# A change to a kernel

A Trainium2 kernel in Tile. Each change is traced through the code before it is run; then its result is given, and at the end why.

## The inputs

From the reference program:

~~~python
D_MODEL = 1024
BATCH = 1
SEQ = 512
DEPTH = 2
DEC_BATCH = 1
DEC_SEQ = 64
PAST_LEN = 1024
CHUNK = 64
POOL_WIDTH = 512
POOL_GROUPS = 4
POOL_GROUP_WIDTH = POOL_WIDTH // POOL_GROUPS
POOL_WINDOWS = (2, 4, 8, 16)
POOL_STATE = max(POOL_WINDOWS) - 1
N_HEADS = 8
HEAD_DIM = 64
ATTN_WIDTH = N_HEADS * HEAD_DIM
IDX_HEADS = 8
IDX_DIM = 32
TOPK_MAX = 256
QUERY_BLOCK = 128
ROPE_THETA = 10000.0
EPS = 1e-6
IN_SIZES = (POOL_WIDTH, POOL_WIDTH, ATTN_WIDTH, ATTN_WIDTH, ATTN_WIDTH,
            IDX_HEADS * IDX_DIM, IDX_DIM, IDX_HEADS, ATTN_WIDTH, D_MODEL, D_MODEL)
IN_COLS = sum(IN_SIZES)
kernel_name = 'streaming_pool_dsa_hybrid_step'
_drawn_inputs = setup_inputs
def setup_inputs(seed: int = 0) -> dict:
    key = jax.random.key(seed)
    ks = jax.random.split(key, 16)
    f32 = jnp.float32
    return {
        'x_prompt': jax.random.normal(ks[0], (BATCH, SEQ, D_MODEL), f32),
        'x_sample': jax.random.normal(ks[1], (DEC_BATCH, DEC_SEQ, D_MODEL), f32),
        'cache_k': jax.random.normal(ks[2], (DEPTH, DEC_BATCH, PAST_LEN, N_HEADS, HEAD_DIM), f32),
        'cache_v': jax.random.normal(ks[3], (DEPTH, DEC_BATCH, PAST_LEN, N_HEADS, HEAD_DIM), f32),
        'cache_kidx': jax.random.normal(ks[4], (DEPTH, DEC_BATCH, PAST_LEN, IDX_DIM), f32),
        'state_pool': jax.random.normal(ks[5], (DEPTH, DEC_BATCH, POOL_STATE, POOL_WIDTH), f32),
        'norm_g': 1.0 + 0.02 * jax.random.normal(ks[6], (DEPTH, D_MODEL), f32),
        'w_in': jax.random.normal(ks[7], (DEPTH, D_MODEL, IN_COLS), f32) * D_MODEL ** -0.5,
        'w_pool_mix': jax.random.normal(ks[8], (DEPTH, POOL_GROUPS, POOL_GROUP_WIDTH, POOL_GROUP_WIDTH), f32) * POOL_GROUP_WIDTH ** -0.5,
        'pool_scale': 1.0 + 0.02 * jax.random.normal(ks[9], (DEPTH, POOL_WIDTH), f32),
        'w_pool_out': jax.random.normal(ks[10], (DEPTH, POOL_WIDTH, D_MODEL), f32) * POOL_WIDTH ** -0.5,
        'w_attn_out': jax.random.normal(ks[11], (DEPTH, ATTN_WIDTH, D_MODEL), f32) * ATTN_WIDTH ** -0.5,
        'w_o': jax.random.normal(ks[12], (DEPTH, D_MODEL, D_MODEL), f32) * D_MODEL ** -0.5,
        'final_norm_g': 1.0 + 0.02 * jax.random.normal(ks[13], (D_MODEL,), f32),
    }
def setup_inputs(seed=0):
    import zlib
    import numpy as np
    out = dict(_drawn_inputs(seed))
    spreads = {}
    factors = {'pool_scale': 6.945,
     'final_norm_g': 7.502,
     'cache_k': 3.334,
     'cache_v': 2.703,
     'cache_kidx': 3.03}
    for name, (base, spread) in spreads.items():
        noise = np.random.default_rng([zlib.crc32(name.encode()), seed]).standard_normal(out[name].shape)
        drawn = base * np.exp(spread * noise) if base else spread * noise
        out[name] = __import__('jax').numpy.asarray(drawn.astype(out[name].dtype))
    for name, factor in factors.items():
        out[name] = (out[name] * factor).astype(out[name].dtype)
    return out
~~~

## The kernel

This version passes the check below. Parts that the changes do not touch are left out, as marked.

~~~python
from contextlib import ExitStack
import numpy as np
import concourse.bass as bass
import concourse.tile as tile
from concourse import mybir
from concourse._compat import with_exitstack
from concourse.masks import make_identity
F32 = mybir.dt.float32
F32R = mybir.dt.float32r
AF = mybir.ActivationFunctionType
OP = mybir.AluOpType
P = 128
D = 1024
TP = 512
TS = 64
T = TP + TS
HT = T // 2
DEPTH = 2
PAST = 1024
NS = PAST + TS
NSH = NS // 2
NH = 8
HD = 64
ID = 32
WIN = (2, 4, 8, 16)
PST = 15
EPS = 1e-6
KP = 128
KS_SEL = 256
NEG_OUT = -3.0e38
NEG_SEL = -3.4e38
NEG_CUT = -3.2e38
NEG_MASK = -1.0e30
SHUF = list(range(16, 32)) + list(range(16))
PTW = 13 * P
NPROB = 8
NTMP = 8
NQ = 18
ROOM = 1.0
EPS_T = 0.15
MARGIN = 0.7
UNITS = 4
ORDER = [(n, i) for n in ("u", "z") for i in range(4)]
for _m in range(4):
    ORDER += [("gp", 2 * _m), ("gp", 2 * _m + 1), ("po", _m)]
for _m in range(4):
    ORDER += [("k", _m), ("q", _m), ("v", _m)]
ORDER += [("za", i) for i in range(4)] + [("ga", i) for i in range(8)]
class Plan:
    DVE_2X = ("tensor_scalar", "tensor_copy")
    def __init__(self):
        self.free = dict.fromkeys(("pe", "act", "dve", "pool", "dma"), 0.0)
        self.there = {}
        self.todo = []
        self.last = {}
        self.rings = {}
        self.func = None
    @property
    def now(self):
        return self.free["pe"]
    @staticmethod
    def span(ap):
        dims = ap.ap
        step, n = dims[0]
        p, lo = divmod(ap.offset, step) if step else (0, ap.offset)
        hi = lo
        for s, k in dims[1:]:
            if s < 0:
                lo += s * (k - 1)
            else:
                hi += s * (k - 1)
        return p, p + n, lo, hi + 1
    def ready(self, ap, eng=None):
        p0, p1, lo, hi = self.span(ap)
        return max((t + (0.0 if by == eng == "pe" else late) for a, b, c, d, t, by, late in self.there.get(ap.tensor.name, ())
                    if a < p1 and p0 < b and c < hi and lo < d), default=0.0)
    def wrote(self, ap, t, by=None, late=0.0):
        r = self.span(ap)
        had = self.there.setdefault(ap.tensor.name, [])
        had[:] = [x for x in had if not (r[0] <= x[0] and x[1] <= r[1] and r[2] <= x[2] and x[3] <= r[3])]
        had.append(r + (t, by, late))
    def cost(self, eng, op, out, ins, func):
        n = 1
        for k in out.shape[1:]:
            n *= k
        from_psum = any(x.space == bass.MemoryType.PSUM for x in ins)
        if eng == "pe":
            rows = max(n, 4 if op == "transpose" else 1)
            if op == "transpose":
                return 0.107 * n / P
            return max(n / 2400.0, 0.03) if ins[0].dtype == F32R else 4 * max(n, 64) / 2400.0
        if eng == "act":
            t = 0.07 + 0.84e-3 * n
            if func is not None and func not in (AF.Copy, AF.Square, AF.Relu) and func != self.func:
                self.func = func
                t += 1.3
            return t
        if eng == "dve":
            if op in ("max", "tensor_reduce"):
                n = 1
                for k in ins[0].shape[1:]:
                    n *= k
            return 0.08 + (0.53e-3 if op in self.DVE_2X and not from_psum else 1.04e-3) * n
        if eng == "pool":
            return 0.14 + (2.13e-3 if op == "tensor_tensor" else 0.75e-3) * n
        return 0.5
    def run(self, eng, op, args, kw):
        outs, ins = [], []
        named = dict(kw)
        pos = list(args)
        for key in ("out", "accum_out"):
            if named.get(key) is not None:
                outs.append(named.pop(key))
        if "out" not in kw and pos:
            outs.insert(0, pos.pop(0))
        func = None
        for x in pos + list(named.values()):
            if hasattr(x, "tensor"):
                ins.append(x)
            elif isinstance(x, AF):
                func = x
        start = max([self.free[eng]] + [self.ready(x, eng) for x in ins] + [self.ready(x, eng) for x in outs])
        end = start + self.cost(eng, op, outs[0], ins, func)
        self.free[eng] = end
        late = 0.12
        if eng == "dma":
            n = 1
            for k in outs[0].shape[1:]:
                n *= k
            late = 2.0 + 4 * outs[0].shape[0] * n / 180e3
        for x in outs:
            self.wrote(x, end, eng, late)
        for x in outs + ins:
            self.last[x.tensor.name] = end
    def slot(self, tag, n, tile_):
        ring = self.rings.setdefault(tag, [])
        if len(ring) == n:
            self.wrote(tile_, self.last.get(ring.pop(0), 0.0))
        ring.append(tile_.tensor.name)
        return tile_
    def need(self, eng, *aps, room=None):
        now, e = self.now, self.free[eng]
        if room is not None and e - now > room:
            return False
        t = max([self.ready(x, eng) for x in aps], default=0.0)
        return t <= (now - MARGIN if eng == "pe" else max(e, now) + EPS_T)
    def start(self, gen, rank=1):
        item = [rank, len(self.todo), gen, None]
        self.todo.append(item)
        self.todo.sort(key=lambda x: x[0])
        self.step(item)
        return item
    def step(self, item):
        try:
            item[3] = next(item[2])
        except StopIteration:
            if item in self.todo:
                self.todo.remove(item)
    def pump(self):
        on = True
        while on:
            on = False
            for item in list(self.todo):
                if item[3]():
                    self.step(item)
                    on = True
                    break
    def finish(self, *items):
        while any(x in self.todo for x in items):
            self.pump()
            if any(x in self.todo for x in items):
                self.free["pe"] += 0.1
class Engine:
    def __init__(self, plan, name, engine):
        self.plan, self.name, self.engine = plan, name, engine
    def __getattr__(self, op):
        f = getattr(self.engine, op)
        def call(*args, **kw):
            self.plan.run(self.name, op, args, kw)
            return f(*args, **kw)
        return call
@with_exitstack
def encoder_step(ctx: ExitStack, tc: tile.TileContext, a: dict):
    nc = tc.nc
    plan = Plan()
    pe, act, dve, pool, dma = (Engine(plan, n, e) for n, e in (
        ("pe", nc.tensor), ("act", nc.scalar), ("dve", nc.vector), ("pool", nc.gpsimd), ("dma", nc.sync)))
    need, start = plan.need, plan.start
    one = ctx.enter_context(tc.tile_pool(name="one", bufs=1))
    rot = ctx.enter_context(tc.tile_pool(name="rot", bufs=1))
    psum = ctx.enter_context(tc.tile_pool(name="psum", bufs=1, space=bass.MemoryType.PSUM))
    dram = ctx.enter_context(tc.tile_pool(name="dram", bufs=1, space=bass.MemoryType.DRAM))
    ctx.enter_context(tc.manual_schedule())
    def fix(name, shape, dtype=F32):
        return one.tile(shape, dtype, name=name)
    def tmp(n=T, dtype=F32):
        return rot.tile([P, 608], dtype, name="tmp", tag="tmp", bufs=NTMP)[:, :n]
    def quart(dtype=F32):
        return rot.tile([P, 2 * T], dtype, name="quart", tag="quart", bufs=NQ)
    def big(dtype=F32R):
        return rot.tile([P, 3584], dtype, name="big", tag="big", bufs=2)
    def prob():
        return rot.tile([P, 512], F32, name="prob", tag="prob", bufs=NPROB)
    def ps_mm():
        return plan.slot("mm", 2, psum.tile([P, 2, 512], F32, name="mm", tag="mm", bufs=2))
    def ps_s():
        return plan.slot("sm", 4, psum.tile([P, 512], F32, name="sm", tag="sm", bufs=4))
    def halves(x):
        return x.rearrange("p (a b) -> p a b", a=2)
    def when(cond, fn, rank=1):
        def go():
            yield cond
            fn()
        return start(go(), rank)
# ... lines 215 to 218 left out
    state = {"load": 0, "split": 0, "next": 0}
    def load_to(n):
        while state["load"] < min(n, len(pieces)):
            i = state["load"]
            l, j = pieces[i]
            raw_of[i] = rot.tile([P, 1024], F32, name="raw", tag="raw", bufs=3)
            dma.dma_start(raw_of[i], a["w"][l, j])
            state["load"] += 1
    def split_to(n):
        while state["split"] < min(n, len(pieces)):
            i = state["split"]
            load_to(i + 1)
            x = raw_of.pop(i)
            w = rot.tile([P, 2, 1024], F32R, name="whl", tag="whl", bufs=3)
            act.copy(w[:, 0], x)
            pool.tensor_tensor(w[:, 1], x, w[:, 0].bitcast(F32), op=OP.subtract)
            split_of[i] = w
            state["split"] += 1
    def weights():
        i = state["next"]
        state["next"] += 1
        split_to(i + 1)
        load_to(i + 4)
        w = split_of.pop(i)
        return w, i
    def split(h, lo, src, engine_l=None):
        act.copy(h, src)
        (engine_l or pool).tensor_tensor(lo, src, h.bitcast(F32), op=OP.subtract)
    ident = fix("ident", [P, P])
    make_identity(nc, ident)
    ones = fix("ones", [P, 1])
    dve.memset(ones, 1.0)
    scratch = fix("scratch", [P, 1])
    def preload(func):
        act.activation(scratch, ones, func)
    preload(AF.Sqrt)
    gains = fix("gains", [P, DEPTH + 1, 8])
    pscale = fix("pscale", [P, DEPTH, 4])
    icnt = fix("icnt", [P, 4, PST])
    spool = fix("spool", [P, DEPTH, 4, PST])
    def small_consts():
        dma.dma_start(pscale, a["pool_scale"])
        dma.dma_start(icnt, a["icnt"])
        dma.dma_start(spool, a["state"])
    mask0 = fix("mask0", [P, P])
    dve.memset(mask0, 0.0)
# ... lines 265 to 276 left out
    pool.memset(kiw.bitcast(F32), 0.0)
    Rt = fix("Rt", [P, T])
    Ct = fix("Ct", [P, T])
    St = fix("St", [P, T])
    rcol = fix("rcol", [P, 5, 4])
    wcol = fix("wcol", [P, 4, 8])
    tau = fix("tau", [P, 8])
    stat = fix("stat", [P, 2, 64])
    n_stat = [0]
    def stats():
        i = n_stat[0] % 16
        n_stat[0] += 1
        return stat[:, 0, 4 * i:4 * i + 4]
    qs_d = [[[dram.tile([P, T - P], F32, name=f"qs_{l}_{i}_{b}") for b in range(2)] for i in range(2)] for l in range(DEPTH)]
    x1 = [dram.tile([P, T], F32, name=f"x1_{m}") for m in range(8)]
    mp_d = [[dram.tile([P, T], F32, name=f"mp_{l}_{m}") for m in range(8)] for l in range(DEPTH)]
    def product(ps, w, xh, xl, nk, off=0):
        for k in range(nk):
            c = slice(off + k * P, off + (k + 1) * P)
            wh, wl = w[:, 0, c], w[:, 1, c]
            for s in range(2):
                cols = slice(s * HT, (s + 1) * HT)
                h, lo = xh[k // 2][:, (k % 2) * T:(k % 2 + 1) * T][:, cols], xl[k // 2][:, (k % 2) * T:(k % 2 + 1) * T][:, cols]
                o = ps[:, s, :HT]
                pe.matmul(o, lhsT=wh, rhs=h, start=k == 0, stop=False)
                pe.matmul(o, lhsT=wh, rhs=lo, start=False, stop=False)
                pe.matmul(o, lhsT=wl, rhs=h, start=False, stop=k == nk - 1)
            plan.pump()
    def block(xh, xl, nk=8):
        w, i = weights()
        split_to(i + 3)
        ps = ps_mm()
        product(ps, w, xh, xl, nk)
        return ps
    class Entry:
        def __init__(self, l):
            self.l = l
            self.h = [quart(F32R) for _ in range(4)] if l < DEPTH else None
            self.lo = [quart(F32R) for _ in range(4)] if l < DEPTH else None
            self.acc = rot.tile([P, T], F32, name="acc", tag="acc", bufs=1)
        def add(self, k, x):
            c = slice((k % 2) * T, (k % 2 + 1) * T)
            g = gains[:, self.l, k:k + 1]
            if self.h is not None:
                h = self.h[k // 2][:, c]
                act.activation(h, x, AF.Copy, scale=g)
                dve.scalar_tensor_tensor(self.lo[k // 2][:, c], x, g, h.bitcast(F32), op0=OP.mult, op1=OP.subtract)
            if k == 0:
                act.activation(self.acc, x, AF.Square)
            else:
                sq = tmp()
                act.activation(sq, x, AF.Square)
                (dve if k % 2 else pool).tensor_tensor(self.acc, sq, self.acc, op=OP.add)
        def added(self, k, x):
            c = slice((k % 2) * T, (k % 2 + 1) * T)
            g = gains[:, self.l, k:k + 1]
            yield lambda: need("act", x)
            if self.h is not None:
                h = self.h[k // 2][:, c]
                act.activation(h, x, AF.Copy, scale=g)
            sq = tmp() if k else self.acc
            act.activation(sq, x, AF.Square)
            if self.h is not None:
                yield lambda: need("dve", h)
                dve.scalar_tensor_tensor(self.lo[k // 2][:, c], x, g, h.bitcast(F32), op0=OP.mult, op1=OP.subtract)
            if k:
                eng = "dve" if k % 2 else "pool"
                yield lambda: need(eng, sq, self.acc)
                (dve if k % 2 else pool).tensor_tensor(self.acc, sq, self.acc, op=OP.add)
        def norm_a(self):
            ps = ps_s()
            for j in range(5):
                t0 = min(j * P, T - P)
                pe.matmul(ps[:, j:j + 1], lhsT=self.acc[:, t0:t0 + P], rhs=ones, start=True, stop=True)
            ms, r, u = rcol[:, :, 0], rcol[:, :, 1], rcol[:, :, 2]
            dve.tensor_scalar(ms, ps[:, 0:5], 1.0 / D, EPS, op0=OP.mult, op1=OP.add)
            act.activation(u, ms, AF.Sqrt)
            dve.reciprocal(r, u)
            dve.tensor_tensor(u, r, r, op=OP.mult)
            dve.tensor_tensor(u, u, ms, op=OP.mult)
            dve.tensor_scalar(u, u, -0.5, 1.5, op0=OP.mult, op1=OP.add)
            dve.tensor_tensor(r, r, u, op=OP.mult)
        def norm_b(self):
            ps, ps2 = ps_s(), ps_s()
            for j in range(5):
                pe.transpose((ps[:, j * P:(j + 1) * P] if j < 4 else ps2[:, :P]), rcol[:, j, 1:2].to_broadcast([P, P]), ident)
            act.copy(Rt[:, :TP], ps)
            dve.tensor_copy(Rt[:, TP:], ps2[:, P - TS:P])
    def prepare_ki(l):
        rk = rot.tile([P, 1024], F32, name="raw", tag="raw", bufs=3)
        rki = rk[:, :320].rearrange("p (k c) -> p k c", k=8)
        dma.dma_start(rk[:, :320], a["w_ki"][l])
        def ki_split():
            act.copy(kiw[:, :, 0:40], rki)
            pool.tensor_tensor(kiw[:, :, 64:104], rki, kiw[:, :, 0:40].bitcast(F32), op=OP.subtract)
        return ki_split
    def layer(l, x):
        xh, xl = x.h, x.lo
        def table(name):
            t = tmp()
            dma.dma_start(t, a["rope"][name])
            return t
        load_to(state["next"] + 2)
        ci_raw, si_raw = table(0), table(1)
        rc = quart()[:, :PAST]
        dma.dma_start(rc, a["c_kidx"][l])
        wm = quart()
        dma.dma_start(wm[:, :512], a["w_mix"][l])
        ps_k = ps_mm()
        for k in range(8):
            c = (k % 2) * T
            for s in range(2):
                cols = slice(c + s * HT, c + (s + 1) * HT)
                pe.matmul(ps_k[:, s, :HT], lhsT=kiw[:, k], rhs=xh[k // 2][:, cols], start=k == 0, stop=False)
                pe.matmul(ps_k[:, s, :HT], lhsT=kiw[:, k], rhs=xl[k // 2][:, cols], start=False, stop=k == 7)
        kt = tmp()
        act.copy(halves(kt[0:40]), ps_k[64:104, :, :HT])
        kr = tmp()
        dve.tensor_tensor(halves(kr[0:40]), ps_k[0:40, :, :HT], halves(kt[0:40]), op=OP.add)
        x.norm_a()
        ps_q0 = block(xh, xl)
        x.norm_b()
        CI, SI = tmp(), tmp()
        dve.tensor_tensor(CI, ci_raw, Rt, op=OP.mult)
        dve.tensor_tensor(SI, si_raw, Rt, op=OP.mult)
        QS = big()
        QSv = QS.rearrange("p (h t) -> p h t", h=8)
        done = set()
        def rope(ps, out, C, S):
            sh = tmp()
            dve.stream_shuffle(halves(sh), ps, SHUF)
            dve.tensor_tensor(halves(out), ps, halves(C), op=OP.mult)
            return sh
        def qi_out(b, ps):
            qr = tmp()
            sh = rope(ps[:, :, :HT], qr, CI, SI)
            h, lo = tmp(dtype=F32R), tmp(dtype=F32R)
            dve.tensor_tensor(sh, sh, SI, op=OP.mult)
            dve.tensor_tensor(qr, qr, sh, op=OP.add)
            def go():
                yield lambda: need("act", qr)
                act.copy(h, qr)
                yield lambda: need("dve", h)
                dve.tensor_tensor(lo, qr, h.bitcast(F32), op=OP.subtract)
                for i, s in enumerate((h, lo)):
                    yield lambda: need("dma", s)
                    dma.dma_start(qs_d[l][i][b], s[:, P:T].bitcast(F32))
                for i in range(4):
                    src = qs_d[l][i % 2][b]
                    yield lambda: need("dma", src)
                    dma.dma_start(QSv[32 * i:32 * i + 32, 4 * b:4 * b + 4, :].bitcast(F32),
                                  src.rearrange("(m r) t -> r m t", m=4))
                done.add(("qi", b))
            start(go(), 0)
        qi_out(0, ps_q0)
        ko = tmp()
        sh = tmp()
        KS = quart(F32R)[:, :T]
        dve.stream_shuffle(sh[0:32], kr[0:32], SHUF)
        dve.tensor_tensor(kr[32:40], kr[32:40], Rt[32:40], op=OP.mult)
        pool.tensor_tensor(sh[0:32], sh[0:32], SI[0:32], op=OP.mult)
        pool.tensor_tensor(ko[0:32], kr[0:32], CI[0:32], op=OP.mult)
        pool.tensor_tensor(ko[0:32], ko[0:32], sh[0:32], op=OP.add)
        KC = quart(F32R)[:, :PAST]
        wmx = quart(F32R)
        def ki_stack():
            yield lambda: need("act", ko[0:32])
            act.copy(KS[0:32], ko[0:32])
            act.copy(KS[32:64], ko[0:32])
            yield lambda: need("pool", KS[0:64])
            for r in (64, 96):
                pool.tensor_tensor(KS[r:r + 32], ko[0:32], KS[0:32].bitcast(F32), op=OP.subtract)
            dma.dma_start(a["o_kidx"][l], ko[0:32])
            yield lambda: need("pe", kr[32:40])
            ps = ps_s()
            for j in range(4):
                t0 = P * j if j else T - P
                pe.matmul(ps[:, 8 * j:8 * j + 8], lhsT=kr[32:40, t0:t0 + P], rhs=ident[32:40, 32:40], start=True, stop=True)
            dve.tensor_scalar(wcol[:, 1:4], ps[:, 8:32].rearrange("p (j h) -> p j h", j=3), 8 ** -0.5, None, op0=OP.mult)
            dve.tensor_scalar(wcol[0:64, 0, 0:4], ps[64:128, 0:8:2], 8 ** -0.5, None, op0=OP.mult)
            dve.tensor_scalar(wcol[64:128, 0, 0:4], ps[64:128, 1:8:2], 8 ** -0.5, None, op0=OP.mult)
            yield lambda: need("act", rc, room=1.0)
            act.copy(KC, rc)
            yield lambda: need("dve", KC, room=1.0)
            dve.tensor_tensor(KC[64:128], rc[64:128], KC[64:128].bitcast(F32), op=OP.subtract)
            done.add("ki")
            yield lambda: need("act", wm, room=1.0)
            act.copy(wmx[:, 0:512], wm[:, :512])
            yield lambda: need("pool", wmx, room=1.0)
            pool.tensor_tensor(wmx[:, 512:1024], wm[:, :512], wmx[:, 0:512].bitcast(F32), op=OP.subtract)
            done.add("wm")
        start(ki_stack(), 1)
        ps_q1 = block(xh, xl)
        qi_out(1, ps_q1)
        macc = quart()
        sacc = quart()
        smask = sacc
        def room(*aps):
            return lambda: need("dve", *aps, room=ROOM)
        def score_room(*aps):
            return lambda: need("pe", *aps) and need("dve", room=ROOM) and need("act", room=ROOM)
        def select():
            mv = {1: macc[:, 0:256], 2: macc[:, 256:640], 3: macc[:, 640:1152]}
# ... lines 480 to 483 left out
            for j in (1, 2, 3):
                n = P * (j + 1)
                acc = mv[j]
                for h in range(8):
                    yield score_room(QS, KS, wcol)
                    ps = ps_s()
                    pe.matmul(ps[:, :n], lhsT=QSv[:, h, (j - 1) * P:j * P], rhs=KS[:, :n], start=True, stop=True)
                    r = prob()
                    act.activation(r[:, :n], ps[:, :n], AF.Relu, scale=ID ** -0.5)
                    w = wcol[:, j, h:h + 1]
                    if h == 0:
                        dve.tensor_scalar(acc, r[:, :n], w, 0.0, op0=OP.mult, op1=OP.add)
                    else:
                        dve.scalar_tensor_tensor(acc, r[:, :n], w, acc, op0=OP.mult, op1=OP.add)
                dve.memset(acc[0:64, n - 64:n], NEG_OUT)
            yield from top((1, mv[1]), (2, mv[2]), (3, mv[3]))
            for hp in range(4):
                for c0, n in ((0, 512), (512, 512), (PAST, TS)):
                    yield score_room(QSs, KC)
                    ps = ps_s()
                    rhs = KC[:, c0:c0 + n] if c0 < PAST else KS[:, TP:]
                    pe.matmul(ps[:, :n], lhsT=QSs[:, hp * P:(hp + 1) * P], rhs=rhs, start=True, stop=True)
                    r = prob()
                    act.activation(r[:, :n], ps[:, :n], AF.Relu, scale=ID ** -0.5)
                    acc = sacc[:, c0:c0 + n]
                    w = wcol[:, 0, hp:hp + 1]
                    if hp == 0:
                        dve.tensor_scalar(acc, r[:, :n], w, 0.0, op0=OP.mult, op1=OP.add)
                    else:
                        dve.scalar_tensor_tensor(acc, r[:, :n], w, acc, op0=OP.mult, op1=OP.add)
            sw = quart()
            yield lambda: need("act", sacc, room=1.0)
# ... lines 516 to 576 left out
        pst = rot.tile([P, 4, 2, PST], F32, name="pst", tag="pst", bufs=1)
        pooled = {}
        def u_job(g):
# ... lines 580 to 586 left out
            W = 2 * PST + T
            n = W - PST
            def go():
                yield lambda: need("pool", ux)
                pool.tensor_copy(pst[:, g, 0], ux[:, TP:TP + PST])
                pool.tensor_copy(pst[:, g, 1], ux[:, W - PST:W])
                s, lo = ux, 0
                sums = [tmp(608) for _ in range(2 if g else 1)]
                for i in range(g + 1):
                    d = 1 << i
                    t = sums[i % 2]
                    yield room(s)
                    dve.tensor_tensor(t[:, lo + d:W], s[:, lo + d:W], s[:, lo:W - d], op=OP.add)
                    s, lo = t, lo + d
                pl = tmp(608)
                yield room()
                dve.scalar_tensor_tensor(pl[:, :n], s[:, PST:W], 1.0 / WIN[g], ux[:, PST:W], op0=OP.mult, op1=OP.subtract)
                dve.tensor_tensor(pl[:, 0:PST], s[:, PST:2 * PST], icnt[:, g], op=OP.mult)
                dve.tensor_tensor(pl[:, 0:PST], pl[:, 0:PST], ux[:, PST:2 * PST], op=OP.subtract)
                ph = quart(F32R)
                yield lambda: need("act", pl)
                act.copy(ph[:, :TP], pl[:, :TP])
                act.copy(ph[:, TP:T], pl[:, TP + PST:n])
                yield lambda: need("pool", ph[:, :T])
                pool.tensor_tensor(ph[:, T:T + TP], pl[:, :TP], ph[:, :TP].bitcast(F32), op=OP.subtract)
                pool.tensor_tensor(ph[:, T + TP:], pl[:, TP + PST:n], ph[:, TP:T].bitcast(F32), op=OP.subtract)
                pooled[g] = ph
                if len(pooled) == 4:
                    dma.dma_start(a["o_pool"][l], pst)
# ... lines 616 to 623 left out
            def go():
                sg = tmp()
                yield lambda: need("act", zt)
                act.activation(sg, zt, AF.Sigmoid)
                yield lambda: need("pool", sg)
                pool.tensor_tensor(sg, sg, zt, op=OP.mult)
                yield lambda: g in pooled and "wm" in done and need("pe", pooled[g], wmx) and need("dve", sg, room=ROOM)
                ph = pooled.pop(g)
                wh, wl = wmx[:, g * P:(g + 1) * P], wmx[:, 512 + g * P:512 + (g + 1) * P]
                av = tmp()
                for s in range(2):
                    ps = ps_s()
                    cols = slice(s * HT, (s + 1) * HT)
                    h, lo = ph[:, :T][:, cols], ph[:, T:][:, cols]
                    pe.matmul(ps[:, :HT], lhsT=wh, rhs=h, start=True, stop=False)
                    pe.matmul(ps[:, :HT], lhsT=wh, rhs=lo, start=False, stop=False)
                    pe.matmul(ps[:, :HT], lhsT=wl, rhs=h, start=False, stop=True)
                    dve.scalar_tensor_tensor(av[:, cols], ps[:, :HT], pscale[:, l, g:g + 1], sg[:, cols], op0=OP.mult, op1=OP.mult)
                c = slice((g % 2) * T, (g % 2 + 1) * T)
                yield lambda: need("act", av)
                act.copy(ah[g // 2][:, c], av)
                yield lambda: need("pool", ah[g // 2][:, c])
                pool.tensor_tensor(al[g // 2][:, c], av, ah[g // 2][:, c].bitcast(F32), op=OP.subtract)
# ... lines 647 to 652 left out
            def go():
                yield lambda: need("act", zt)
                act.activation(zt, zt, AF.Sigmoid)
# ... lines 656 to 658 left out
        def gp_job(m):
            sgs[m] = sigmoid_gate()
        def po_job(m2):
# ... lines 662 to 665 left out
            for i in range(2):
# ... lines 667 to 669 left out
                act.copy(halves(pb), ps[:, :, :HT])
                def go(pb=pb, sg=sgs.pop(2 * m2 + i), m=2 * m2 + i):
                    yield lambda: need("pool", pb, sg)
                    pool.tensor_tensor(pb, pb, sg, op=OP.mult)
                    yield lambda: need("dma", pb)
                    dma.dma_start(mp_d[l][m], pb)
                start(go(), 2)
        def head_tables():
            for raw, t in zip((table(2), table(3)), (Ct, St)):
                yield lambda: need("pool", raw)
                pool.tensor_tensor(t, raw, Rt, op=OP.mult)
# ... lines 681 to 688 left out
            def go():
                yield lambda: need("pool", sh)
                pool.tensor_tensor(sh, sh, St, op=OP.mult)
                pool.tensor_tensor(kr, kr, sh, op=OP.add)
                yield lambda: need("act", kr)
                for e in range(2):
                    r = slice(64 * e, 64 * e + 64)
                    act.copy(kq[r, e * TP:(e + 1) * TP], kr[r, :TP])
                act.copy(kss[:, 0, p], kr[:, TP:])
                dma.dma_start(a["o_k"][l, p], kr)
                for e in range(2):
                    r = slice(64 * e, 64 * e + 64)
                    h = kq[r, e * TP:(e + 1) * TP]
                    yield lambda: need("pool", h)
                    pool.tensor_tensor(kq[64 - 64 * e:128 - 64 * e, e * TP:(e + 1) * TP], kr[r, :TP], h.bitcast(F32), op=OP.subtract)
                pool.tensor_tensor(kss[:, 1, p], kr[:, TP:], kss[:, 0, p].bitcast(F32), op=OP.subtract)
                kv[p] = kq[:, :2 * TP]
# ... lines 706 to 710 left out
            def go():
                yield lambda: need("dve", sh)
                dve.tensor_tensor(sh, sh, St, op=OP.mult)
                dve.tensor_tensor(qr, qr, sh, op=OP.add)
                yield lambda: p < 2 or logits_of.get(p - 2, 0) == 8
                for e in range(2):
                    r = slice(64 * e, 64 * e + 64)
                    yield lambda: need("act", qr)
                    act.copy(qz[p % 2][0][r, e], qr[r, :TP])
                    act.copy(qzs[r, 0, p, e], qr[r, TP:])
                    act.copy(qz[p % 2][0][64 - 64 * e:128 - 64 * e, e], qr[r, :TP])
                    yield lambda: need("dve", qz[p % 2][0][r, e], qzs[r, 0, p, e])
                    dve.tensor_tensor(qz[p % 2][1][r, e], qr[r, :TP], qz[p % 2][0][r, e].bitcast(F32), op=OP.subtract)
                    dve.tensor_tensor(qzs[r, 1, p, e], qr[r, TP:], qzs[r, 0, p, e].bitcast(F32), op=OP.subtract)
                q_there.add(p)
# ... lines 726 to 732 left out
            def go():
                yield lambda: need("pe", vt) and need("act", room=1.0)
                pv = ps_s()
                for j in range(4):
                    pe.transpose(pv[:, j * P:(j + 1) * P], vt[:, j * P:(j + 1) * P], ident)
                pv2 = ps_s()
                pe.transpose(pv2[:, :P], vt[:, T - P:T], ident)
                for j in range(5):
                    act.activation(vf[:, j * P:(j + 1) * P], pv[:, j * P:(j + 1) * P] if j < 4 else pv2[:, :P], AF.Copy,
                                   scale=rcol[:, j, 1:2])
                src = vf[:, :TP].rearrange("p (b e d) -> p b e d", b=4, e=2)
                vv = vq[:, :1024].rearrange("p (b e s d) -> p b e s d", b=4, e=2, s=2)
                yield lambda: need("act", vf, room=1.0)
                act.copy(vv[:, :, :, 0], src)
                act.copy(vss[64:128, 0, p], vf[64:128, TP:TP + P])
                dma.dma_start(a["o_v"][l, p], vf[:, :TP + P])
                yield lambda: need("pool", vq)
                pool.tensor_tensor(vv[:, :, :, 1], src, vv[:, :, :, 0].bitcast(F32), op=OP.subtract)
                pool.tensor_tensor(vss[64:128, 1, p], vf[64:128, TP:TP + P], vss[64:128, 0, p].bitcast(F32), op=OP.subtract)
                vv_of[p] = vq
                v_there.add(p)
# ... lines 754 to 820 left out
        def sample():
            lms, sts = {}, {}
            def part(p, name):
                raw = rot.tile([P, 1024], F32, name="raw", tag="raw", bufs=3)
# ... lines 825 to 910 left out
        outs = []
# ... lines 912 to 949 left out
        mh = [quart(F32R) for _ in range(4)]
        ml = [quart(F32R) for _ in range(4)]
        mps = {}
        def merged(m):
            if m < 8:
                mps[m] = tmp()
                dma.dma_start(mps[m], mp_d[l][m])
        merged(0)
        last = []
        for m2 in range(4):
            w, n = weights()
            split_to(n + 3)
            for i in range(2):
                m = 2 * m2 + i
                merged(m + 1)
                if i == 0:
                    act.activation(gr[m2], gr[m2], AF.Sigmoid)
                ps = ps_mm()
                product(ps, w, oh, ol, 4, off=512 * i)
                c = slice(i * T, (i + 1) * T)
                zt = gr[m2][:, c]
                dve.tensor_tensor(halves(zt), ps[:, :, :HT], halves(zt), op=OP.mult)
                dve.tensor_tensor(zt, zt, mps.pop(m), op=OP.add)
                def go(m2=m2, c=c, zt=zt):
                    yield lambda: need("act", zt)
                    act.copy(mh[m2][:, c], zt)
                    yield lambda: need("dve", mh[m2][:, c])
                    dve.tensor_tensor(ml[m2][:, c], zt, mh[m2][:, c].bitcast(F32), op=OP.subtract)
                last.append(start(go(), 1))
        plan.finish(*last)
        del oh, ol
        preload(AF.Sqrt)
        nxt = Entry(l + 1)
        xs = {}
        def residual(m):
            if m < 8:
                xs[m] = tmp()
                dma.dma_start(xs[m], a["x"][m] if l == 0 else x1[m])
        residual(0)
        yo = []
        last = []
        for m in range(8):
            residual(m + 1)
            if m == 3 and l + 1 < DEPTH:
                ki_split = prepare_ki(l + 1)
            ps = block(mh, ml)
            if m == 3 and l + 1 < DEPTH:
                ki_split()
            r = xs.pop(m)
            if l + 1 < DEPTH:
                xn = r
            else:
                if m % 2 == 0:
                    yo.append(quart())
                xn = yo[-1][:, (m % 2) * T:(m % 2 + 1) * T]
            dve.tensor_tensor(halves(xn), ps[:, :, :HT], halves(r), op=OP.add)
            def go(m=m, xn=xn):
                if l + 1 < DEPTH:
                    dma.dma_start(x1[m], xn)
                yield from nxt.added(m, xn)
            last.append(start(go(), 1))
        plan.finish(*last)
        return nxt, yo
    x = Entry(0)
    xt = {}
    for k in range(8):
        xt[k] = tmp()
        dma.dma_start(xt[k], a["x"][k])
        if k == 0:
            dma.dma_start(gains, a["gains"])
            ki_split = prepare_ki(0)
        if k == 1:
            ki_split()
        if k in (3, 6):
            load_to(1 + (k == 6))
        x.add(k, xt.pop(k))
        if k == 6:
            split_to(1)
    small_consts()
    for l in range(DEPTH):
        x, yo = layer(l, x)
    x.norm_a()
    x.norm_b()
    for k in range(8):
        t = yo[k // 2][:, (k % 2) * T:(k % 2 + 1) * T]
        g = gains[:, DEPTH, k:k + 1]
        dve.scalar_tensor_tensor(t, t, g, Rt, op0=OP.mult, op1=OP.mult)
        dma.dma_start(a["o_y"][k], t)
HEAD_ORDER = [h * 16 + s * 32 + i for h in range(2) for s in range(2) for i in range(16)]
def _pieces():
    at = dict(zip(("u", "z", "q", "k", "v", "qi", "ki", "wi", "za", "gp", "ga"),
                  np.cumsum([0, 512, 512, 512, 512, 512, 256, 32, 8, 512, 1024]).tolist()))
    cols = lambda n, b: at[n] + P * b + np.arange(P)
    heads = lambda n, p: at[n] + np.concatenate([(2 * p + e) * HD + np.array(HEAD_ORDER) for e in range(2)])
    win = lambda c: ("w_in", c)
    seq = [win(cols("qi", b)) for b in range(2)]
    for n, i in ORDER:
        seq.append(("w_pool_out", i) if n == "po" else win((heads if n in "kq" else cols)(n, i)))
    seq += [("w_attn_out", m) for m in range(4)]
    seq += [("w_o", m) for m in range(8)]
    return seq, at
def _shapes_only():
    pos = np.concatenate([np.arange(TP), PAST + np.arange(TS)]).astype(np.float32)
    out = np.empty((4, P, T), np.float32)
    for n, d in ((0, ID), (2, HD)):
        inv = (10000.0 ** (-np.arange(0, d, 2, dtype=np.float32) / np.float32(d)).astype(np.float64)).astype(np.float32)
        ang = (pos[None, :] * inv[:, None]).astype(np.float32).astype(np.float64)
        r = np.arange(P)
        f = (r % 32) % 16 + (16 * ((r % 64) // 32) if d == HD else 0)
        sign = np.where(r % 32 < 16, -1.0, 1.0)[:, None]
        out[n] = np.cos(ang)[f].astype(np.float32)
        out[n + 1] = (sign * np.sin(ang)[f]).astype(np.float32)
    icnt = np.empty((P, 4, PST), np.float32)
    for g, w in enumerate(WIN):
        icnt[:, g] = (1.0 / np.minimum(np.arange(PST) + 1, w)).astype(np.float32)
    return out, icnt
_OUT_SHAPES = {
    "o_y": (8, P, T), "o_k": (DEPTH, 4, P, T), "o_v": (DEPTH, 4, P, 5 * P), "o_kidx": (DEPTH, ID, T),
    "o_pool": (DEPTH, P, 4, 2, PST),
}
def kernel(**inputs):
# ... lines 1071 to 1073 left out
    seq, at = _pieces()
# ... lines 1075 to 1078 left out
    rows = lambda w: w.reshape(-1, P, w.shape[1]).transpose(1, 0, 2)
    w = np.empty((DEPTH, len(seq), P, 1024), np.float32)
    for l in range(DEPTH):
        for j, (name, what) in enumerate(seq):
# ... lines 1083 to 1100 left out
    arrays["c_kidx"] = c(np.tile(inp["cache_kidx"][:, 0].transpose(0, 2, 1), (1, 4, 1)))
# ... lines 1102 to 1105 left out
    for n, v in arrays.items():
        v = c(v)
        feeds[f"in_{n}_dram"] = v
        args[n] = nc.dram_tensor(f"in_{n}_dram", v.shape, F32, kind="ExternalInput").ap()
    for n, shape in _OUT_SHAPES.items():
        args[n] = nc.dram_tensor(f"out_{n}_dram", shape, F32, kind="ExternalOutput").ap()
# ... lines 1112 to 1123 left out
    parts = lambda t, s: c(t[:, s][:, None])
# ... lines 1125 to 1128 left out
~~~

## The check

Each version is built for the chip and then run in the instruction-level simulator with its race detector on. The run must end, and the outputs must be finite and agree with the reference within bounds. A version can fail by a data race, a semaphore race, a deadlock, NaN or inf, wrong values, a read of memory that it has not written, or a refusal by the build. The simulator fills memory that was never written with NaN and refuses most reads of bytes that still belong to an earlier tile. Tile gives a tile its slot at its first write; tiles of one tag take their slots in the order in which the code first writes them, while other ready work may be reordered; a deadlock over slots is found when the kernel is built.

## Change 1, to the kernel above

~~~diff
--- before.py
+++ after.py
@@ -40,6 +40,10 @@
 EPS_T = 0.15
 MARGIN = 0.7
 UNITS = 4
+FIRST_DVE = (3, 5, 7)
+NORM_B = 3
+CUT = 320
+END_POOL = ((3,), (3,))
 ORDER = [(n, i) for n in ("u", "z") for i in range(4)]
 for _m in range(4):
     ORDER += [("gp", 2 * _m), ("gp", 2 * _m + 1), ("po", _m)]
@@ -290,17 +294,19 @@
     qs_d = [[[dram.tile([P, T - P], F32, name=f"qs_{l}_{i}_{b}") for b in range(2)] for i in range(2)] for l in range(DEPTH)]
     x1 = [dram.tile([P, T], F32, name=f"x1_{m}") for m in range(8)]
     mp_d = [[dram.tile([P, T], F32, name=f"mp_{l}_{m}") for m in range(8)] for l in range(DEPTH)]
+    def step(ps, w, xh, xl, k, nk, off=0, parts=((0, 0, HT), (1, HT, T))):
+        c = slice(off + k * P, off + (k + 1) * P)
+        wh, wl = w[:, 0, c], w[:, 1, c]
+        for s, t0, t1 in parts:
+            cols = slice((k % 2) * T + t0, (k % 2) * T + t1)
+            h, lo = xh[k // 2][:, cols], xl[k // 2][:, cols]
+            o = ps[:, s, :t1 - t0]
+            pe.matmul(o, lhsT=wh, rhs=h, start=k == 0, stop=False)
+            pe.matmul(o, lhsT=wh, rhs=lo, start=False, stop=False)
+            pe.matmul(o, lhsT=wl, rhs=h, start=False, stop=k == nk - 1)
     def product(ps, w, xh, xl, nk, off=0):
         for k in range(nk):
-            c = slice(off + k * P, off + (k + 1) * P)
-            wh, wl = w[:, 0, c], w[:, 1, c]
-            for s in range(2):
-                cols = slice(s * HT, (s + 1) * HT)
-                h, lo = xh[k // 2][:, (k % 2) * T:(k % 2 + 1) * T][:, cols], xl[k // 2][:, (k % 2) * T:(k % 2 + 1) * T][:, cols]
-                o = ps[:, s, :HT]
-                pe.matmul(o, lhsT=wh, rhs=h, start=k == 0, stop=False)
-                pe.matmul(o, lhsT=wh, rhs=lo, start=False, stop=False)
-                pe.matmul(o, lhsT=wl, rhs=h, start=False, stop=k == nk - 1)
+            step(ps, w, xh, xl, k, nk, off)
             plan.pump()
     def block(xh, xl, nk=8):
         w, i = weights()
@@ -314,19 +320,6 @@
             self.h = [quart(F32R) for _ in range(4)] if l < DEPTH else None
             self.lo = [quart(F32R) for _ in range(4)] if l < DEPTH else None
             self.acc = rot.tile([P, T], F32, name="acc", tag="acc", bufs=1)
-        def add(self, k, x):
-            c = slice((k % 2) * T, (k % 2 + 1) * T)
-            g = gains[:, self.l, k:k + 1]
-            if self.h is not None:
-                h = self.h[k // 2][:, c]
-                act.activation(h, x, AF.Copy, scale=g)
-                dve.scalar_tensor_tensor(self.lo[k // 2][:, c], x, g, h.bitcast(F32), op0=OP.mult, op1=OP.subtract)
-            if k == 0:
-                act.activation(self.acc, x, AF.Square)
-            else:
-                sq = tmp()
-                act.activation(sq, x, AF.Square)
-                (dve if k % 2 else pool).tensor_tensor(self.acc, sq, self.acc, op=OP.add)
         def added(self, k, x):
             c = slice((k % 2) * T, (k % 2 + 1) * T)
             g = gains[:, self.l, k:k + 1]
@@ -336,20 +329,35 @@
                 act.activation(h, x, AF.Copy, scale=g)
             sq = tmp() if k else self.acc
             act.activation(sq, x, AF.Square)
-            if self.h is not None:
+            if self.h is None:
+                act.activation(x, x, AF.Copy, scale=g)
+            else:
                 yield lambda: need("dve", h)
                 dve.scalar_tensor_tensor(self.lo[k // 2][:, c], x, g, h.bitcast(F32), op0=OP.mult, op1=OP.subtract)
             if k:
                 eng = "dve" if k % 2 else "pool"
                 yield lambda: need(eng, sq, self.acc)
                 (dve if k % 2 else pool).tensor_tensor(self.acc, sq, self.acc, op=OP.add)
-        def norm_a(self):
+        def first(self, k, x):
+            c = slice((k % 2) * T, (k % 2 + 1) * T)
+            g = gains[:, self.l, k:k + 1]
+            h = self.h[k // 2][:, c]
+            if k % 2:
+                dve.tensor_scalar(h, x, g, None, op0=OP.mult)
+            else:
+                act.activation(h, x, AF.Copy, scale=g)
+            dve.scalar_tensor_tensor(self.lo[k // 2][:, c], x, g, h.bitcast(F32), op0=OP.mult, op1=OP.subtract)
+            sq = tmp() if k else self.acc
+            act.activation(sq, x, AF.Square)
+            if k:
+                (dve if k in FIRST_DVE else pool).tensor_tensor(self.acc, sq, self.acc, op=OP.add)
+        def norm_a(self, starts=(0, P, 2 * P, 3 * P, T - P)):
+            n = len(starts)
             ps = ps_s()
-            for j in range(5):
-                t0 = min(j * P, T - P)
+            for j, t0 in enumerate(starts):
                 pe.matmul(ps[:, j:j + 1], lhsT=self.acc[:, t0:t0 + P], rhs=ones, start=True, stop=True)
-            ms, r, u = rcol[:, :, 0], rcol[:, :, 1], rcol[:, :, 2]
-            dve.tensor_scalar(ms, ps[:, 0:5], 1.0 / D, EPS, op0=OP.mult, op1=OP.add)
+            ms, r, u = rcol[:, :n, 0], rcol[:, :n, 1], rcol[:, :n, 2]
+            dve.tensor_scalar(ms, ps[:, :n], 1.0 / D, EPS, op0=OP.mult, op1=OP.add)
             act.activation(u, ms, AF.Sqrt)
             dve.reciprocal(r, u)
             dve.tensor_tensor(u, r, r, op=OP.mult)
@@ -370,35 +378,50 @@
             act.copy(kiw[:, :, 0:40], rki)
             pool.tensor_tensor(kiw[:, :, 64:104], rki, kiw[:, :, 0:40].bitcast(F32), op=OP.subtract)
         return ki_split
-    def layer(l, x):
+    def layer(l, x, arrive):
         xh, xl = x.h, x.lo
         def table(name):
             t = tmp()
             dma.dma_start(t, a["rope"][name])
             return t
-        load_to(state["next"] + 2)
+        w, n = weights()
+        if l:
+            split_to(n + 3)
         ci_raw, si_raw = table(0), table(1)
         rc = quart()[:, :PAST]
         dma.dma_start(rc, a["c_kidx"][l])
         wm = quart()
         dma.dma_start(wm[:, :512], a["w_mix"][l])
-        ps_k = ps_mm()
+        ps_k, ps_q0 = ps_mm(), ps_mm()
         for k in range(8):
+            if k == 7:
+                plan.finish(*x.coming)
+            arrive(k)
             c = (k % 2) * T
             for s in range(2):
                 cols = slice(c + s * HT, c + (s + 1) * HT)
                 pe.matmul(ps_k[:, s, :HT], lhsT=kiw[:, k], rhs=xh[k // 2][:, cols], start=k == 0, stop=False)
                 pe.matmul(ps_k[:, s, :HT], lhsT=kiw[:, k], rhs=xl[k // 2][:, cols], start=False, stop=k == 7)
+            step(ps_q0, w, xh, xl, k, 8)
+            plan.pump()
         kt = tmp()
         act.copy(halves(kt[0:40]), ps_k[64:104, :, :HT])
         kr = tmp()
         dve.tensor_tensor(halves(kr[0:40]), ps_k[0:40, :, :HT], halves(kt[0:40]), op=OP.add)
         x.norm_a()
-        ps_q0 = block(xh, xl)
-        x.norm_b()
-        CI, SI = tmp(), tmp()
-        dve.tensor_tensor(CI, ci_raw, Rt, op=OP.mult)
-        dve.tensor_tensor(SI, si_raw, Rt, op=OP.mult)
+        if l == 0:
+            small_consts()
+        w, n = weights()
+        split_to(n + 3)
+        ps_q1 = ps_mm()
+        for k in range(8):
+            step(ps_q1, w, xh, xl, k, 8)
+            plan.pump()
+            if k == NORM_B:
+                x.norm_b()
+                CI, SI = tmp(), tmp()
+                dve.tensor_tensor(CI, ci_raw, Rt, op=OP.mult)
+                dve.tensor_tensor(SI, si_raw, Rt, op=OP.mult)
         QS = big()
         QSv = QS.rearrange("p (h t) -> p h t", h=8)
         done = set()
@@ -466,7 +489,6 @@
             pool.tensor_tensor(wmx[:, 512:1024], wm[:, :512], wmx[:, 0:512].bitcast(F32), op=OP.subtract)
             done.add("wm")
         start(ki_stack(), 1)
-        ps_q1 = block(xh, xl)
         qi_out(1, ps_q1)
         macc = quart()
         sacc = quart()
@@ -992,49 +1014,84 @@
             residual(m + 1)
             if m == 3 and l + 1 < DEPTH:
                 ki_split = prepare_ki(l + 1)
+            if l + 1 == DEPTH and m % 2 == 0:
+                yo.append(quart())
+            if l + 1 == DEPTH and m == 7:
+                break
             ps = block(mh, ml)
             if m == 3 and l + 1 < DEPTH:
                 ki_split()
             r = xs.pop(m)
-            if l + 1 < DEPTH:
-                xn = r
-            else:
-                if m % 2 == 0:
-                    yo.append(quart())
-                xn = yo[-1][:, (m % 2) * T:(m % 2 + 1) * T]
+            xn = r if l + 1 < DEPTH else yo[-1][:, (m % 2) * T:(m % 2 + 1) * T]
             dve.tensor_tensor(halves(xn), ps[:, :, :HT], halves(r), op=OP.add)
             def go(m=m, xn=xn):
                 if l + 1 < DEPTH:
                     dma.dma_start(x1[m], xn)
                 yield from nxt.added(m, xn)
             last.append(start(go(), 1))
-        plan.finish(*last)
-        return nxt, yo
+        nxt.coming = last
+        if l + 1 < DEPTH:
+            return nxt
+        def ending(s, t0, t1, ps, starts):
+            n = t1 - t0
+            xn = yo[-1][:, T + t0:T + t1]
+            dve.tensor_tensor(xn, ps[:, s, :n], xs[7][:, t0:t1], op=OP.add)
+            sq = tmp()[:, :n]
+            yield lambda: need("act", xn)
+            act.activation(sq, xn, AF.Square)
+            act.activation(xn, xn, AF.Copy, scale=gains[:, DEPTH, 7:8])
+            yield lambda: need("dve", sq)
+            dve.tensor_tensor(nxt.acc[:, t0:t1], sq, nxt.acc[:, t0:t1], op=OP.add)
+            yield lambda: need("pe", nxt.acc[:, t0:t1])
+            nxt.norm_a(starts)
+            yield lambda: need("pe", rcol)
+            po = ps_s()
+            for j in range(len(starts)):
+                pe.transpose(po[:, j * P:(j + 1) * P], rcol[:, j, 1:2].to_broadcast([P, P]), ident)
+            act.copy(Rt[:, t0:t0 + 2 * P], po[:, :2 * P])
+            if len(starts) > 2:
+                act.copy(Rt[:, t0 + 2 * P:t1], po[:, 5 * P - n:3 * P])
+            R = Rt[:, t0:t1].unsqueeze(1).to_broadcast([P, 2, n])
+            for q in range(4):
+                eng = "pool" if q in END_POOL[s] else "dve"
+                y = halves(yo[q])[:, :, t0:t1]
+                yield lambda: need(eng, Rt)
+                (pool if eng == "pool" else dve).tensor_tensor(y, y, R, op=OP.mult)
+                yield lambda: need("dma", y)
+                dma.dma_start(a["o_y"][2 * q:2 * q + 2, :, t0:t1].rearrange("b p t -> p b t"), y)
+        w, n = weights()
+        ps = ps_mm()
+        ends = []
+        for s, t0, t1, starts in ((0, 0, CUT, (0, P, CUT - P)), (1, CUT, T, (CUT, T - P))):
+            for k in range(8):
+                step(ps, w, mh, ml, k, 8, parts=((s, t0, t1),))
+                plan.pump()
+            if s == 0:
+                plan.finish(*last)
+            ends.append(start(ending(s, t0, t1, ps, starts), s))
+        plan.finish(*ends)
     x = Entry(0)
-    xt = {}
+    x.coming = []
+    xt = []
+    ki_split = None
     for k in range(8):
-        xt[k] = tmp()
-        dma.dma_start(xt[k], a["x"][k])
+        if k % 2 == 0:
+            xt.append(quart())
+        dma.dma_start(xt[-1][:, (k % 2) * T:(k % 2 + 1) * T], a["x"][k])
         if k == 0:
             dma.dma_start(gains, a["gains"])
             ki_split = prepare_ki(0)
         if k == 1:
+            load_to(1)
+    def arrive(k):
+        x.first(k, xt[k // 2][:, (k % 2) * T:(k % 2 + 1) * T])
+        if k == 0:
             ki_split()
-        if k in (3, 6):
-            load_to(1 + (k == 6))
-        x.add(k, xt.pop(k))
-        if k == 6:
+        if k == 2:
             split_to(1)
-    small_consts()
-    for l in range(DEPTH):
-        x, yo = layer(l, x)
-    x.norm_a()
-    x.norm_b()
-    for k in range(8):
-        t = yo[k // 2][:, (k % 2) * T:(k % 2 + 1) * T]
-        g = gains[:, DEPTH, k:k + 1]
-        dve.scalar_tensor_tensor(t, t, g, Rt, op0=OP.mult, op1=OP.mult)
-        dma.dma_start(a["o_y"][k], t)
+    x = layer(0, x, arrive)
+    for l in range(1, DEPTH):
+        x = layer(l, x, lambda k: None)
 HEAD_ORDER = [h * 16 + s * 32 + i for h in range(2) for s in range(2) for i in range(16)]
 def _pieces():
     at = dict(zip(("u", "z", "q", "k", "v", "qi", "ki", "wi", "za", "gp", "ga"),
~~~

### Trace

1. Hunks in order.
 - Constants `FIRST_DVE`, `NORM_B`, `CUT`, `END_POOL` are added.
 - `step` takes over the body of `product`, with optional column parts.
 - `Entry.add` goes; `first` comes; `added` scales `x` in place when `h is None`; `norm_a` takes `starts`.
 - The `layer` head calls `weights()` early (tags `raw`, `whl`), holds `ps_k` and `ps_q0` together (tag `mm`, 2), calls `arrive(k)`, and runs q1 with `norm_b` inside.
 - The later `block` before `qi_out(1)` goes.
 - The tail returns without finishing `last`; layer 1 gets `ending` in two column parts.
 - The entry section puts x into four `quart` tiles and moves `ki_split` and `first` into `arrive`.

2. `step`: for k=0, 3 and 7 the slices are `(k % 2) * T + t0` to `+ t1`, the same columns as before; start and stop fall on k==0 and k==nk-1. With `parts=((0,0,320),)` the output is 320 fp32 columns in bank 0; `(1,320,576)` gives 256 in bank 1. Both are within the 512 per bank that the Trainium skill's PSUM page allows, and each part opens its group in its own bank. The arithmetic is unchanged.

3. `first`: `dve.tensor_scalar(h, x, g, None, op0=OP.mult)` has an fp32 `[P,1]` scalar and writes F32R, a dtype the Vector engine already writes for `lo`. `acc` is first written at k=0 by the Square, then read at k=1. Each `h` and `lo` half is written in `arrive(k)` before that k's matmuls.

4. PSUM tag `mm`: `ps_k` and `ps_q0` fill both slots. `ps_q1` needs `ps_k`'s, whose readers (`act.copy(halves(kt...` and the add into `kr`) are written before it. The `sm` tiles of `norm_a` and `norm_b` number three of four.

5. Layer 1 starts with `x.coming` perhaps unfinished. Could matmul k read `h` before `added(k)` writes it? Item 7 starts after block 7, and `if k == 7: plan.finish(*x.coming)` closes it. Item 6 has eight pumps during block 7, each about 0.7 µs of plan time. It needs about 0.9 µs for the add, 1.1 for two activations and 0.7 for `lo`, so it is emitted around the fourth pump.

6. `tmp`, 8 slots, with no pump now between `qi_out(0)` and `qi_out(1)`: live are kr, CI, SI, qr0, ko, sh1, qr1, which is seven. sh0 and the key shuffle tile have had all their readers written. CI and SI then retire, leaving room for h and lo. Eight suffices.

7. `ending`: s=0 has starts 0, 128, 192. `Rt[:, 256:320]` takes `po[:, 320:384]`, that is the third start's tokens 256 to 319, which is right. s=1 has starts 320 and 448, 256 columns. Can `norm_a` of part 1 overwrite `rcol` before part 0's transposes? Part 0's `norm_a` comes out around the eighth pump of part 1's matmuls, before `ending(1)` starts. Part 1's `acc` add then follows part 0's `rcol` chain on the Vector engine, so `need("pe", rcol)` is true first, and rank 0 is tried first. `plan.finish(*last)` precedes part 0, so `acc` has all earlier terms.

8. `raw`, bufs=3, in layer 0. The entry loop writes `rk` (`prepare_ki(0)` at k==0) and raw0 (`load_to(1)` at k==1). Then `layer` calls `weights()` with i=0: `split_to(1)` reads raw0 with `act.copy` and the Pool subtract, and `load_to(4)` writes raw1, raw2, raw3. The readers of `rk` are in `ki_split()`, which now sits in `arrive(0)`, later in the code. In the old code `ki_split()` ran at k==1, before any load.
 So raw1 takes the third slot, raw2 takes raw0's freed slot, and raw3 finds rk, raw1 and raw2 all unread. raw1 and raw2 are split only by the second `weights()` and `split_to(n + 3)`. raw3 therefore waits for `rk`. (With strict rotation raw2 already waits for it.)

9. Is `rk`'s release reachable while that DMA waits? Its readers are `act.copy(kiw[:, :, 0:40], rki)` and a Pool subtract that depends on the copy. On ScalarE the copy is written after `first(0)`: `act.activation(h, x, AF.Copy, scale=g)`. The x and gains DMAs were issued earlier on the sync queue, so those inputs arrive. This alone would let it through.

10. Step 9 omitted the slot of `h`. `h` is a `quart` tile whose first write is that activation. The order of first writes in tag `quart` is: xt0 to xt3, then `rc` (`dma.dma_start(rc, a["c_kidx"][l])`), then `wm`, then `h[0]`, `lo[0]`. There are slots enough (18), but tiles of one tag get their first writes in code order, so `h[0]` comes after `rc` and `wm`.
 Both `rc` and `wm` are sync-queue DMAs written after raw3's. The chain is: raw3's DMA waits for `rk`'s readers; the ScalarE reader stands behind `first(0)`; `first(0)` waits for the turn of `rc` and `wm`; those stand on the sync queue behind raw3's DMA. That is a closed cycle.

11. What could open it? Other ready work may be reordered, so the `rk` copy could pass `first(0)`, or the `rc` DMA could pass raw3's. The kernel enters `tc.manual_schedule()`, which points to each engine keeping the written order. No printed line moves either instruction. `arrive(2)`'s `split_to(1)` is idle, since `weights()` already split piece 0; the loads at the head thus run further ahead than the staged `arrive` calls suggest.

12. Remaining places: `R = Rt[...].unsqueeze(1).to_broadcast(...)` has step 0 on a later dim, partitions from dim 0, all in SBUF, which suits Pool and Vector. The `o_y` DMA has matching shapes [P, 2, n]. Lines of `part`, `keys` and others are left out; the finding lies at the head of layer 0 and does not rest on them.

13. Weighing: values, PSUM and the tail close. The one fault found is four live `raw` tiles over three slots, tied by the `quart` first-write order into a cycle between the sync queue and ScalarE. It would be found at build, before anything runs. The doubt is how freely the scheduler may pass a blocked instruction. The forecast is a deadlock.

Verdict before the run: it deadlocks (chance of passing: 36 in 100).

### Result

The version deadlocked.

~~~text
DeadlockException: Deadlock detected!
Tile raw_173 (needed by I-174, InstDMACopy from kernel.py::184) is waiting for a slot of tag 'raw' (without tag= or offset=, a tile's tag is its name) of pool 'rot' (bufs=3); all of that tag's slots are held by raw_152, raw_169, raw_171.
If the tiles on a line above must be live at the same time, raise bufs= for their tag or give some of them another tag.
  line 1169, in kernel: with tile.TileContext(nc) as tc:
~~~

## Trying a fix

Steps 8 to 10 found this. `raw_173` is piece 3's tile; by written order, `raw_152` is `rk`, and `raw_169` and `raw_171` are pieces 1 and 2, filling bufs=3. A repair must put `rk`'s readers, `ki_split()`, before `weights()` and outside the `quart` cycle.

~~~diff
--- before.py
+++ after.py
@@ -1083,9 +1083,8 @@
             ki_split = prepare_ki(0)
         if k == 1:
+            ki_split()
             load_to(1)
     def arrive(k):
         x.first(k, xt[k // 2][:, (k % 2) * T:(k % 2 + 1) * T])
-        if k == 0:
-            ki_split()
         if k == 2:
             split_to(1)
~~~

The copy and subtract of `rk` now need only its own DMA and `kiw`, so its slot frees for piece 2 and piece 0's slot frees for piece 3. No tile is added. The `quart` count at layer 1's head can reach 18 of 18: `mh`, `ml`, `h`, `lo`, `rc`, `wm`. The hidden risks are timing in `ending`, where both parts share `rcol`, and `added(6)` coming late. Both look ordered by the plan, so a pass is likelier than not. Chance of passing: 74 in 100.

The patched version passed the check.

The run confirms that the written order, with `ki_split()` before the loads at the head, builds and gives right values in the simulator; it was not run on a chip. The patch cures the fault for the check. It gives up `first(0)` preceding the `kiw` copy on ScalarE. "A repair must put" is too strong: loading one piece fewer at the head would also fit three slots. `split_to(1)` in `arrive(2)` stays idle.

## Why change 1 failed

The rule, stated by the message, is that a tile waits while all slots of its tag are held. It decides the case because a slot comes free only through its tile's last use, here a reader, and a reader that stands behind the blocked load can never free it. Before the change, `ki_split()` at `k == 1` was written ahead of every `load_to`, so the readers of `rk` depended on no later load.

On a chip. The build stops while the instructions are being ordered, so no program exists and nothing reaches a chip.

On a chip. The build stops while the instructions are being ordered, so no program exists and nothing reaches a chip.

The trace in hindsight. The forecast of a deadlock was right, and by the real cause. Steps 8 to 10 decided it.

The result settles step 8's alternative: piece 0's freed slot was reused, so raw2 did not wait for `rk` as strict rotation would have had it. It also settles step 11's doubt, since no reordering opened the block. The `quart` link of step 10 stays likely, because the message does not name it and the patched version moves the readers clear of it.

Steps 5 and 7 rested on estimated pump times. The failing version never reached them. The patched version passed with those lines unchanged, so the order that the build produced gave right values in that run; the estimated times themselves were not measured.

To carry over. When a change moves a tile's readers later or prefetches of the same tag earlier, count in code order the tiles of that tag whose last reader is still unwritten at each new first write, against `bufs`. Then follow whether the last reader of any one of them can be reached without the blocked instruction.
